# A change to a kernel

A Trainium2 kernel in raw Bass. Each change is traced through the code before it is run; then its result is given, and at the end why.

## The inputs

From the reference program:

~~~python
D_MODEL = 1024
BATCH = 1
SEQ = 256
DEPTH = 2
CHUNK = 64
N_A_LAYERS = DEPTH // 2
N_B_LAYERS = DEPTH - N_A_LAYERS
MLA_HEADS = 8
Q_LORA = 384
KV_LORA = 256
NOPE_DIM = 128
ROPE_DIM = 64
V_DIM = 128
ROPE_THETA = 10000.0
Q_BLOCK = 128
B_HEADS = 16
B_HEAD_DIM = 64
LEFT_CHUNKS = 8
BAND = (LEFT_CHUNKS + 1) * CHUNK
MAX_REL = 256
REL_TABLE = MAX_REL + CHUNK
D_FF = -(-8 * D_MODEL // (3 * 256)) * 256
EPS = 1e-6
DEPTH_2 = 1
HEAD_DIM = 64
N_HEADS_MOBA = 8
N_HEADS_SB = 8
MOBA_WIDTH = N_HEADS_MOBA * HEAD_DIM
SB_WIDTH = N_HEADS_SB * HEAD_DIM
N_BRANCHES = 2
IN_WIDTH = 3 * MOBA_WIDTH + 3 * SB_WIDTH + N_BRANCHES * D_MODEL
MOBA_BLOCK = 256
MOBA_TOPK = 3
MOBA_Q_CHUNK = 16
SB_Q_BLOCK = 128
D_FF_2 = 2816
CONV_WIDTH = 3
REL_BUCKETS = 32
REL_MAX_DIST = 128
NORM_EPS = 1e-6
NEG_INF = -1e30
_drawn_inputs = setup_inputs
def setup_inputs(seed=0):
    out = dict(first_inputs(seed))
    for name, value in second_inputs(seed + 1).items():
        if name != "x":
            out[name + "_2"] = value
    return out
def setup_inputs(seed=0):
    import zlib
    import numpy as np
    out = dict(_drawn_inputs(seed))
    spreads = {}
    factors = {'b_ada_2': 3.148, 'g_mix_2': 5.045, 'rel_bias_2': 3.852, 'g_ffn_2': 2.79, 'b_conv_2': 8.0}
    for name, (base, spread) in spreads.items():
        noise = np.random.default_rng([zlib.crc32(name.encode()), seed]).standard_normal(out[name].shape)
        drawn = base * np.exp(spread * noise) if base else spread * noise
        out[name] = __import__('jax').numpy.asarray(drawn.astype(out[name].dtype))
    for name, factor in factors.items():
        out[name] = (out[name] * factor).astype(out[name].dtype)
    return out
~~~

## The kernel

This version passes the check below. Parts that the changes do not touch are left out, as marked.

~~~python
import itertools
from contextlib import ExitStack
import numpy as np
import concourse.bass as bass
from concourse import mybir
F32 = mybir.dt.float32
F32R = mybir.dt.float32r
I32 = mybir.dt.int32
ALU = mybir.AluOpType
ACT = mybir.ActivationFunctionType
T = 256
P = 128
D = 1024
# ... lines 14 to 16 left out
RAW = 4
# ... lines 18 to 55 left out
        for at in range(start, start + n, PIECE):
# ... lines 57 to 68 left out
WEIGHTS = [i for i, p in enumerate(PIECES) if p[0] == "w"]
OF, COUNT = {}, {}
for _w, _i in enumerate(WEIGHTS):
    OF.setdefault(PIECES[_i][1], []).append(_w)
    COUNT[PIECES[_i][1]] = COUNT.get(PIECES[_i][1], 0) + PIECES[_i][3]
def _hi_parts(w):
    _, name, _, k = PIECES[WEIGHTS[w]]
    step = 4 if w < 2 or w in (OF["gu0"][2], OF["gu1"][2]) else 8 if name in FINE else 16
    return [(c, min(c + step, k)) for c in range(0, k, step)]
def _lo_parts(w):
    _, name, _, k = PIECES[WEIGHTS[w]]
    step = 4 if name in FINE else 16
    return [(c, min(c + step, k)) for c in range(0, k, step)]
def _used_up(name, t):
    return OF[name][-1] + 1 if t == COUNT[name] else OF[name][t // PIECE]
# ... lines 84 to 90 stand in the diff
    pairs = list(pairs)
    for i in range(-2, len(pairs)):
        now, nxt, new = ((pairs[j:j + 1] if j >= 0 else []) for j in (i, i + 1, i + 2))
        for p in nxt:
            yield "scale", p
        for p in new:
            yield "scores", p
        for p in now:
            yield "values", p
        for p in nxt:
            yield "turn", (p, 0)
        for p in now:
            yield "chunk", p
        for p in new:
            yield "exp", p
        for p in nxt:
            yield "turn", (p, 1)
def _stick_steps(pairs):
    pairs = list(pairs)
    for i in range(-2, len(pairs)):
        now, nxt, new = ((pairs[j:j + 1] if j >= 0 else []) for j in (i, i + 1, i + 2))
        for p in now:
            yield "values", p
        for p in new:
            yield "sticks", p
        for p in now:
            yield "chunk", p
        for p in nxt:
            yield "sums", p
            yield "stick", p
        for p in new:
            yield "keep", p
def _mixed(units, steps, paces, pair_at, chunk_name, per=1, after=AFTER):
    steps, ahead, at, made, credit = iter(steps), [], {}, set(), 0.0
    def peek():
        if not ahead:
            ahead.extend([s for s in [next(steps, None)] if s is not None])
        return ahead[0] if ahead else None
    def ready(n):
        name, i = ahead[0]
        if name in ("scores", "sticks"):
            need, tiles = pair_at(i), 5
        elif name == "turn":
            need, tiles = ("scale", i[0]), 3
        elif name == "values" and ("stick", i) in at:
            need, tiles = ("stick", i), 9
        else:
            need, tiles = (after[name][0], i), after[name][1]
        return need in at and n >= at[need] + tiles
    def taken(n):
        step = ahead.pop(0)
        at[step] = n
        if step[0] == "turn" and step[1][1] == 1:
            at["turn1", step[1][0]] = n
        if step[0] == "chunk":
            made.update(range(step[1] * per, (step[1] + 1) * per))
        return step
    for n, unit in enumerate(units):
        if unit[0] == chunk_name:
            while unit[1] // 8 not in made:
                peek()
                yield taken(n)
        yield unit
        at[unit] = n
        credit = min(credit + paces[unit[0]], 2.0)
        while peek() is not None and (credit >= 1 or ahead[0][0] in FREE) and ready(n):
            if ahead[0][0] not in FREE:
                credit -= 1
            yield taken(n)
    while peek() is not None:
        yield taken(len(units))
def _mla_used(step, i):
    return _used_up("mla", MLA_AT[step, 2 * i if step == "wuv" else i])
PACE0 = {"wuk": 0.72, "wuq": 0.84, "wuv": 0.2, "wo0": 0.26}
PAIR0 = (18, 18, 44, 44)
AFTER0 = {**AFTER, "exp": ("scores", 9), "scale": ("exp", 3), "values": ("turn1", 7), "chunk": ("values", 0)}
def _units(name):
    return [(name, t) for t in range(COUNT[name])]
# ... lines 169 to 180 stand in the diff
    def tick(self, *events):
        self.n += self.step
        for event in events:
            self.at[event] = self.n
        return self.sem
class Once:
    def __init__(self, e, counted):
        self.e, self.counted, self.reached = e, counted, {}
    def wait_ge(self, signal, event):
        if self.counted:
            self.reach(signal, signal.at[event])
    def wait_latest(self, signal):
        self.reach(signal, signal.n)
    def reach(self, signal, value):
        if value > self.reached.get(id(signal), 0):
# ... lines 196 to 198 left out
    def wait_ge(self, *_):
        return self
    def then_inc(self, sem, n):
        return self
    def matmul(self, *_, **__):
        return self
    def transpose(self, *_, **__):
        return self
    def activation(self, *_, **__):
        return self
# ... lines 209 to 228 left out
def build(nc, a):
    ctx = ExitStack()
    with ctx:
        def sb(name, shape, dt=F32, scope=ctx):
            return scope.enter_context(nc.sbuf_tensor("s_" + name, shape, dt))
# ... lines 234 to 238 left out
        def signal(name, step=1):
# ... lines 240 to 260 left out
        ident = sb("ident", [P, P])
# ... lines 262 to 268 left out
        banks = [ctx.enter_context(nc.psum_tensor(f"bank{i}", [P, 512], F32)) for i in range(8)]
# ... lines 270 to 273 left out
                self.oh, self.ol = out or (sb("oh" + tag, [P, 8, T], F32R, scope), sb("ol" + tag, [P, 8, T], F32R, scope))
# ... lines 275 to 298 left out
        with ExitStack() as scope:
            A1 = Att(scope, "1", 8, 8, (hh, hl), yb[:, 0:3, :].rearrange("p a b -> p (a b)").rearrange("p (a b) -> p a b", a=2))
# ... lines 301 to 303 left out
            A2 = Att(scope, "2", 8, 8)
            bias2 = sb("bias2", [P, 8, T], F32, scope)
        gates, gates2, cact = yb, adacc, adacc[:, 0:D]
        positions = a["xT"][:, FRONT + 8 * T:]
        squares_yg, new_yg, terms, new_term = tmps[:, 0:2, :], tmps[:, 2:4, :], tmps[:, 4:6, :], sqb[2]
        def col(name, j=0, n=1):
            at = COLS[name][0] + j
            return front[:, at:at + n] if at < NFIRST else cols[:, at:at + n]
        def tile_out(name, j):
# ... lines 313 to 318 stand in the diff
        S.x_in = signal("x_in", 16)
        S.pos_in = signal("pos_in", 16)
        S.relb_in, S.relm_in, S.c_in = signal("relb_in", 16), signal("relm_in", 16), signal("c_in", 16)
        S.raw_in = [signal(f"raw_in{i}", 16) for i in range(RAW)]
        S.first_in = [signal(f"first_in{i}", 16) for i in range(len(BLOCKS))]
        S.out_stored = signal("out_stored", 16)
        S.const = signal("const_made")
        S.bias = signal("bias_made")
        S.past = signal("past_only_made")
        S.gemm = signal("product_made")
        S.sums = signal("sums_made")
        S.attn = signal("attention_product_made")
        S.hi = signal("weight_high_made")
        S.xhi = signal("x_high_made")
        S.square = signal("squares_made")
        S.rms = signal("rms_made")
        S.act_out = signal("act_evicted")
        S.soft = signal("act_softmax_made")
        S.trig = signal("act_table_made")
        S.act_tmp = signal("act_tmp_made")
        S.lo = signal("weight_low_made")
        S.ada = signal("ada_product_made")
        S.mod = signal("modulation_made")
        S.xlo = signal("x_low_made")
        S.sqsum = signal("square_sum_made")
        S.cross = signal("cross_term_made")
        S.dve_out = signal("dve_evicted")
        S.resid = signal("residual_made")
        S.score = signal("biased_scores_made")
        S.rot = signal("rope_made")
        S.rot_k = signal("key_rope_made")
        S.swap = signal("rope_halves_swapped")
        S.rope_raw = signal("rope_rows_copied")
        S.swap_in = {event: signal(f"rope_halves_in_{event}", 16) for event in ("key", "query")}
        S.dve_tmp = signal("dve_tmp_made")
        S.result = signal("result_made")
        R_OF = {"x0": 0, "kv": 1, "q": 2, "y0": 0, "x1": 1, "z0": 2, "x2": 0, "y1": 1, "x3": 2, "z1": 0, "x4": 1,
                "x5": 2, "x6": 0}
        ACC_OF = {"x0": 0, "kv": 1, "q": 0, "y0": 1, "x1": 0, "z0": 1, "x2": 0, "y1": 1, "x3": 0, "z1": 1, "x5": 0,
# ... lines 358 to 360 left out
        bank_of = {}
        def sync_program(e, counted):
# ... lines 363 to 370 left out
            def swap_halves(to, src, event):
                q.wait_ge(S.rope_raw, event)
                for j in range(4):
                    e.dma_start(to[32 * j:32 * j + 32, :], src[32 * (j ^ 1):32 * (j ^ 1) + 32, :]).then_inc(
                        S.swap_in[event].tick("rows"), 16)
            for i, (kind, name, at, k) in enumerate(PIECES):
# ... lines 377 to 386 left out
                src = a[name][:, at * P * P:(at + k) * P * P].rearrange("a (p n) -> (a p) n", p=P)
                dst = raw[i % RAW]
                if i >= 2:
                    e.dma_start(dst[:, 0:k * P], src).then_inc(S.raw_in[i % RAW].tick(i), 16)
# ... lines 391 to 395 left out
                if i == last["wo0"] + RAW:
                    q.wait_ge(S.attn, ("o0", "values", 3))
# ... lines 398 to 400 left out
                if i == last["wo1"] + RAW:
                    q.wait_ge(S.score, ("o1", 7, 1))
# ... lines 403 to 407 left out
        def tensor_program(e, counted):
            q = Once(e, counted)
            freed = {}
            def take(b, signal, event):
                if b in freed:
                    q.wait_ge(*freed[b])
                freed[b] = (signal, event)
                return banks[b]
# ... lines 416 to 436 left out
            def first_lead(name, m, nk, xh, xl, made, bs, by):
# ... lines 438 to 440 left out
                for k in range(nk):
                    q.wait_ge(S.xhi, (made, k))
# ... lines 443 to 446 left out
                    q.wait_ge(S.xlo, (made, k))
# ... lines 448 to 458 left out
            def lead(name, m, nk, xh, xl, made, bs, by):
# ... lines 460 to 462 left out
                for k in range(nk):
                    q.wait_ge(S.xhi, (made, k))
# ... lines 465 to 473 left out
                    q.wait_ge(S.xlo, (made, k))
# ... lines 475 to 481 left out
            def tiles(name, n, m, nk, xh, xl, made, b, by, last=0, seven=None):
# ... lines 483 to 488 left out
                for j in range(m):
                    for k in range(nk):
                        q.wait_ge(S.xlo, (made, k))
# ... lines 492 to 508 left out
            def tokens(name, g, nk, xh, xl, made, bs, norm=None):
# ... lines 510 to 512 left out
                for k in range(nk):
                    q.wait_ge(S.xhi, (made, k))
                    for tb in range(2):
                        token_high(name, g, nk, xh, k, tb)
                    q.wait_ge(S.xlo, (made, k))
# ... lines 518 to 521 left out
            def sums(s, b, late=(), acc=2, columns=False):
                out = take(b, S.act_tmp, ("log", s))
                bank_of["sums", s] = b
                sq, first = sqacc[ACC_OF.get(s, 0)], True
# ... lines 526 to 529 left out
                if acc and s not in ("y0", "y1"):
                    summed()
                    for half in range(acc):
                        m = e.matmul(out[:, 0:T], ones[:, :], sq[:, half * T:(half + 1) * T], start=first, stop=True,
                                     skip_group_check=True)
                        first = False
                for i, src in late:
                    q.wait_ge(S.square, (s, i))
                    m = e.matmul(out[:, 0:T], ones[:, :], src, start=first, stop=True, skip_group_check=True)
                    first = False
# ... lines 540 to 548 left out
                m.then_inc(S.sums.tick(s), 1)
            def low_rank_sums(s, b):
# ... lines 551 to 557 left out
                m.then_inc(S.sums.tick(s), 1)
            def norm_columns(s, b):
# ... lines 560 to 565 left out
                m.then_inc(S.sums.tick((s, "columns")), 1)
            def keep_warm(n, b):
                if b in freed:
                    q.wait_ge(*freed[b])
                for _ in range(n):
                    e.matmul(banks[b][:, 0:P], ident[:, :], ones[:, :], start=True, stop=True, skip_group_check=True)
            def scores(s, p, parts, bs):
                pair_banks = []
                for a, b in enumerate(bs):
                    pair_banks.append(take(b, S.score, (s, p, a)))
                    bank_of[s, "scores", p, a] = b
                for i, heads in enumerate(parts):
                    last = i == len(parts) - 1
                    for blk, cols_, rows in ((0, slice(0, P), P), (1, slice(P, 384), T)):
                        for a, (x, y) in enumerate(heads):
                            m = e.matmul(pair_banks[a][:, cols_], x[:, blk * P:(blk + 1) * P], y[:, 0:rows],
                                         start=i == 0 and blk == 0, stop=last, skip_group_check=True)
                            if last and blk == 1:
                                m.then_inc(S.attn.tick((s, "scores", p, a)), 1)
            def turn(s, A, p, a, b):
                bank = take(b, S.soft, (s, "turned", p, a))
                bank_of[s, "turn", p, a] = b
                q.wait_ge(S.score, (s, p, "scaled", a))
# ... lines 589 to 596 stand in the diff
                for kb, keys in ((0, slice(0, T)), (1, slice(T, 384))):
                    for a in range(2):
                        v = A.V[:, kb, (2 * p + a) * dv:(2 * p + a + 1) * dv]
                        if dv == P:
                            out, first = bank[:, a * T + kb * P:(a + 1) * T], a == 0 and kb == 0
                        else:
                            out, first = bank[a * dv:(a + 1) * dv, kb * P:T], kb == 0
                        m = e.matmul(out, v, probs[:, a, keys], start=first, stop=kb == 1, skip_group_check=True)
                m.then_inc(S.attn.tick((s, "values", p)), 1)
            def out_chunk(name, t, xh, xl, made):
                k, j = t // 8, t % 8
                if k == 0 and j % 2 == 0:
                    take(j // 2, S.resid, (name, j + 1))
                    bank_of[name, j] = j // 2
                q.wait_ge(S.xlo, (made, "o", k))
# ... lines 612 to 624 left out
            for step, i in _order0():
                if step == "wuk":
# ... lines 627 to 630 left out
                    q.wait_ge(S.xlo, ("cq", k))
                    product("wuk", i, banks[bank_of["wuk", n - n % 2]][:, (n % 2) * T:(n % 2 + 1) * T], cqh, cql, k,
                            k == 0, k == 1, ("wuk", n - 1) if n % 2 == 1 and k == 1 else None)
                elif step == "wuq":
# ... lines 635 to 642 left out
                    q.wait_ge(S.xlo, ("cq", 2 + k))
# ... lines 644 to 683 left out
            def lead_dn(name, layer):
                take(0, S.resid, (name, 1))
                bank_of[name, 0] = 0
                for k in range(NF):
                    q.wait_ge(S.xlo, (f"p{layer}", k))
# ... lines 689 to 694 left out
            for g in range(2):
                tokens("wkv_v", g, 8, hh, hl, "h2", ((5, 6), (7, 0))[g], (None, "x2")[g])
            for n in (0, 2, 4, 6):
                tiles("wkv_k", n, 2, 8, hh, hl, "h2", (1, 2, 3, 5)[n // 2], S.dve_out)
            def half_parts(A, p):
                return [[(A.Q[lo:lo + 64, p, :], A.K[lo:lo + 64, p, :]) for lo in (0, 64)]]
            for step, i in _order1():
                if step == "wq1":
                    n, k = (i % 2, i // 2) if i < 16 else (i // 8, i % 8)
                    if i % 16 == 0:
                        take(i // 16, S.dve_out, ("wq1", n))
                        bank_of["wq1", n] = i // 16
                    q.wait_ge(S.xlo, ("qx", k))
                    product("wq1", i, banks[i // 16][:, (n % 2) * T:(n % 2 + 1) * T], qh, ql, k,
                            k == 0 and (i >= 16 or n == 0), k == 7,
                            ("wq1", n - 1) if n % 2 == 1 and k == 7 else None)
                elif step == "wo1":
                    out_chunk("wo1", i, A1.oh, A1.ol, "o1")
                elif step == "scores":
# ... lines 714 to 723 stand in the diff
            for b, last, signal_, of in ((5, new_yg, S.square, "yg"), (6, new_term, S.cross, "xy")):
                for j in (6, 7):
                    q.wait_ge(signal_, (of, j))
                    m = e.matmul(banks[b][:, 0:T], ones[:, :], last[:, j - 6, :], start=False, stop=j == 7,
                                 skip_group_check=True)
                m.then_inc(S.sums.tick(of), 1)
            keep_warm(13, 4)
            for g in range(2):
                tokens("win_v", g, 8, hh, hl, "h4", ((6, 5), (7, 0))[g])
            for n in (0, 2, 4, 6):
                tiles("win_k", n, 2, 8, hh, hl, "h4", (1, 2, 3, 5)[n // 2], S.act_out)
            for step, i in _order2():
                if step in ("win_q", "win_g"):
                    n, k = i // 8, i % 8
                    if n % 2 == 0 and k == 0:
                        bank_of[step, n] = n // 2 % 3
                        take(n // 2 % 3, S.act_out, (step, n))
                    q.wait_ge(S.xlo, ("h4", k))
                    product(step, i, banks[n // 2 % 3][:, (n % 2) * T:(n % 2 + 1) * T], hh, hl, k, k == 0, k == 7,
                            (step, n - 1) if n % 2 == 1 and k == 7 else None, (step, i) in HALVED)
                elif step == "scores":
                    q.wait_ge(S.act_out, ("win_k", i // 2 * 2))
                    q.wait_ge(S.act_out, ("win_q", i // 2 * 2))
# ... lines 747 to 749 left out
                elif step == "sticks":
                    q.wait_ge(S.act_out, ("win_k", i // 2 * 2))
                    q.wait_ge(S.act_out, ("win_q", i // 2 * 2))
# ... lines 753 to 760 left out
                    for a, (x, y) in enumerate(heads):
                        e.matmul(pair_banks[a][:, T:384], y[:, P:T], x[:, P:T], start=False, stop=True,
                                 skip_group_check=True).then_inc(S.attn.tick(("sticks", i, a)), 1)
                elif step == "sums":
                    for a in range(2):
                        bank, r = banks[bank_of["sticks", i, a]], A2.PT[i % 2][:, a, :]
                        q.wait_ge(S.past, ("keep", i, a))
# ... lines 768 to 770 left out
                        e.matmul(bank[:, T:384], tri[:, :], r[:, T:384], start=False, stop=True,
                                 skip_group_check=True).then_inc(S.attn.tick(("sums", i, a)), 1)
# ... lines 773 to 776 left out
            for n in range(8):
                bank_of["wbr", n] = (0, 1, 2, 3, 6, 7, 0, 1)[n]
                bank = take(bank_of["wbr", n], S.dve_tmp, ("gated", n))
                for b in range(2):
                    for k in range(4):
                        q.wait_ge(S.xlo, ("o2", "o", 4 * b + k))
# ... lines 783 to 787 left out
                tiles("wout", n, 2, 8, hh, hl, "mix", (6, 7)[n // 2 - 2], S.resid, seven=3 if n == 6 else None)
# ... lines 789 to 792 left out
                tiles("up2", n, 2, 8, hh, hl, "h5", (3, 4, 5, 6, 7, 1, 2)[n // 2 % 7], S.dve_out)
            take(0, S.resid, ("dn2", 0))
            bank_of["dn2", 0] = 0
            for k in range(NF):
                q.wait_ge(S.xlo, ("p2", k))
# ... lines 798 to 803 left out
        def scalar_program(e, counted):
            q = Once(e, counted)
            parts = [(w, i, c) for w in range(len(WEIGHTS)) for i, c in enumerate(_hi_parts(w))]
            def hi_part(limit):
# ... lines 808 to 812 left out
                if w < 2:
# ... lines 814 to 816 left out
                    src = first_w[:, chunk_, :]
                else:
                    q.wait_ge(S.raw_in[p % RAW], p)
                    src = raw[p % RAW][:, at]
                if w >= SPLIT:
                    q.wait_ge(S.gemm, ("used", w - SPLIT))
                e.activation(whi[w % SPLIT][:, at], src, ACT.Copy).then_inc(S.hi.tick((w, c0)), 1)
# ... lines 824 to 830 left out
            def square(s, i, src, into=None, freed=None):
# ... lines 832 to 839 left out
                e.activation(into, src, ACT.Square).then_inc(S.square.tick((s, i)), 1)
            def rms(s, w=T):
                bank = banks[bank_of["sums", s]]
                q.wait_ge(S.sums, s)
                q.wait_latest(S.rms)
                e.activation(logs[:, 0:w], bank[:, 0:w], ACT.Ln, scale=1.0 / NORM_OF.get(s, D),
                             bias=(gs2 if s in NORM_OF else epsc)[:, 0:1]).then_inc(S.act_tmp.tick(("log", s)), 1)
                q.wait_ge(S.act_tmp, ("log", s))
                e.activation(Rs[R_OF[s]][:, 0:w], logs[:, 0:w], ACT.Exp, scale=-0.5).then_inc(
# ... lines 849 to 851 left out
            def exps(s, A, p, scale):
                w = small[p % 3]
                for a in range(2):
                    q.wait_ge(S.score, (s, p, "least"))
                    sc = A.S[p % 2][:, a, :]
                    for blk, at in ((0, slice(0, P)), (1, slice(P, 384))):
                        i = 2 * a + blk
                        m = e.activation(sc[:, at], sc[:, at], ACT.Exp, scale=scale, bias=w[:, 4 + i:5 + i],
# ... lines 860 to 874 stand in the diff
                    q.wait_ge(S.gemm, (name, g))
                    to = V[:, tb, g * 512:(g + 1) * 512]
                    if R is None:
                        m = e.activation(to, bank[:, :], ACT.Copy)
                    else:
                        q.wait_latest(S.rms)
                        m = e.activation(to, bank[:, :], ACT.Copy, scale=R[:, T + tb:T + tb + 1])
                    m.then_inc(S.act_out.tick((name, g, tb)), 1)
            def pair_out(name, n, to, by=1.0):
                bank = banks[bank_of[name, n]]
                q.wait_ge(S.gemm, (name, n))
                e.activation(to(n), bank[:, 0:T], ACT.Copy, scale=by)
                e.activation(to(n + 1), bank[:, T:2 * T], ACT.Copy, scale=by).then_inc(S.act_out.tick((name, n)), 1)
# ... lines 888 to 904 left out
            def last_squares(s, j, src, into):
# ... lines 906 to 908 left out
                e.activation(sqb[into][:, j, :], src, ACT.Square).then_inc(S.square.tick((s, ("six", 3)[j])), 1)
# ... lines 910 to 917 left out
            def x_high(k):
                q.wait_ge(S.first_in[BLOCK_OF[k]], BLOCK_OF[k])
                e.activation(hh[:, k, :], x0[:, k, :], ACT.Copy, scale=col("pre0", k)).then_inc(S.xhi.tick(("h0", k)), 1)
# ... lines 921 to 931 left out
            def low_rank_high(f, n):
                e.activation(cqh[:, f, :], banks[bank_of["wa", n]][:, (f - n) * T:(f - n + 1) * T], ACT.Copy,
                             scale=col("gkv", f) if f < 2 else col("gq", f - 2)).then_inc(S.xhi.tick(("cq", f)), 1)
# ... lines 935 to 943 left out
            e.activation(sinb, tmp[2][:, :], ACT.Sin, scale=front[:, NFIRST:NFIRST + 1]).then_inc(S.trig.tick("sin"), 1)
# ... lines 945 to 947 left out
            e.activation(cosb, tmp[0][:, :], ACT.Sin, scale=-1.0, bias=epsc[:, 1:2]).then_inc(S.trig.tick("cos"), 1)
            hi_part(3)
            q.wait_ge(S.cols_in, "cols")
            bank_squares(0, pair(sqacc[1])).then_inc(S.square.tick(("kv", "all")), 1)
# ... lines 952 to 962 left out
            e.activation(A0.K[:, 8, :], banks[bank_of["wa", 5]][:, 0:T], ACT.Copy).then_inc(S.rope_raw.tick("key"), 1)
# ... lines 964 to 966 left out
            e.activation(A0.Q[:, 8:10, :], pair(banks[bank_of["wuq", 0]]), ACT.Copy).then_inc(S.rope_raw.tick("query"), 1)
# ... lines 968 to 972 left out
            for step, i in _order0():
# ... lines 974 to 981 left out
                elif step == "wuv":
                    if i == 0:
                        q.wait_ge(S.sums, ("kv", "columns"))
                        e.activation(Rs[1][:, T:T + 2], banks[bank_of["columns", "kv"]][:, 0:2], ACT.Copy).then_inc(
# ... lines 986 to 1003 left out
            def add_normed_high(s, made, gain, limit=0):
                for j in range(8):
# ... lines 1006 to 1008 left out
                    e.activation(hh[:, j, :], xT[:, j, :], ACT.Copy, scale=col(gain, j)).then_inc(
# ... lines 1010 to 1015 left out
            def swiglu(layer, s):
                g = f"gu{layer}"
                for n in range(NF):
                    hi_all(_used_up(g, 16 * (n + 1)) + SPLIT)
                    if n == 0:
                        hi_all(_used_up(g, 32) + SPLIT)
                        if layer == 1:
                            q.wait_ge(S.sums, s)
# ... lines 1024 to 1034 left out
            def swiglu_high(layer, n):
                q.wait_ge(S.dve_tmp, (f"gu{layer}", "prod", n))
                e.activation(ph[layer][:, n, :], tmp[3 + n % 3][:, :], ACT.Copy).then_inc(
                    S.xhi.tick((f"p{layer}", n)), 1)
            def new_squares(n, t):
                for j in (2 * n, 2 * n + 1) if n < 3 else (6,) if t == 160 else (7,):
                    e.activation(yg[:, j, :], tile_out("dn1", j), ACT.Copy, scale=col("fpost1", j)).then_inc(
# ... lines 1042 to 1077 left out
            for k in range(8):
                q.wait_ge(S.gemm, ("dn0", 6))
                e.activation(qh[:, k, :], xT[:, k, :], ACT.Copy, scale=col("pre1", k)).then_inc(S.xhi.tick(("qx", k)), 1)
# ... lines 1081 to 1089 left out
                    exps("o1", A1, i, 1.0)
# ... lines 1091 to 1110 left out
            e.activation(logs[:, 0:T], tmp[1][:, :], ACT.Ln, scale=1.0 / D, bias=epsc[:, 0:1]).then_inc(
                S.act_tmp.tick(("log", "x4")), 1)
            q.wait_ge(S.act_tmp, ("log", "x4"))
            e.activation(Rs[R_OF["x4"]][:, 0:T], logs[:, 0:T], ACT.Exp, scale=-0.5).then_inc(S.rms.tick("x4"), 1)
            def modulated_high(s, made, s0):
                for j in range(8):
                    q.wait_ge(S.dve_tmp, (made, j))
                    e.activation(hh[:, j, :], tmp[j % 7][:, :], ACT.Identity,
                                 bias=modv[:, s0 + j:s0 + j + 1]).then_inc(S.xhi.tick((made, j)), 1)
# ... lines 1120 to 1130 left out
            for step, i in _order2():
# ... lines 1132 to 1143 left out
                elif step == "sticks":
                    both = A2.S[i % 2]
                    q.wait_ge(S.attn, ("o2", "values", i - 2) if i >= 6 else ("o2", "turn", i - 2, 1))
                    for a in range(2):
                        bank = banks[bank_of["sticks", i, a]]
                        q.wait_ge(S.attn, ("sticks", i, a))
                        e.activation(both[:, a, :], bank[:, 0:384], ACT.Abs).then_inc(S.soft.tick(("abs", i, a)), 1)
                    q.wait_ge(S.soft, ("abs", i, 1))
                    e.activation(both[:, :, :], both[:, :, :], ACT.Exp, scale=-1.0).then_inc(
                        S.soft.tick(("small", i)), 1)
                    q.wait_ge(S.soft, ("small", i))
# ... lines 1155 to 1164 left out
            q.wait_ge(S.act_out, ("win_g", 14))
# ... lines 1166 to 1168 left out
            for n in range(8):
                hi_all(_used_up("wbr", 8 * n + 8) + SPLIT)
                q.wait_ge(S.dve_tmp, ("mix", n))
                e.activation(hh[:, n, :], tmp[n % 3][:, :], ACT.Copy).then_inc(S.xhi.tick(("mix", n)), 1)
            def x_pair_squares(s, i, ring):
                if i < 3:
                    q.wait_ge(S.resid, (s, 2 * i))
                    src = xT[:, 2 * i:2 * i + 2, :]
# ... lines 1177 to 1191 left out
            def gelu_high(n):
                q.wait_ge(S.dve_tmp, ("up2", "prod", n))
                e.activation(ph[2][:, n, :], tmp[3 + n % 3][:, :], ACT.Copy).then_inc(S.xhi.tick(("p2", n)), 1)
            hi_all(_used_up("up2", 16) + SPLIT)
            for n in range(NF):
                bank = banks[bank_of["up2", 2 * n]]
                q.wait_ge(S.gemm, ("up2", 2 * n))
                if n >= 3:
                    q.wait_ge(S.xlo, ("p2", n - 3))
                else:
                    q.wait_ge(S.xlo, ("h5", 7))
                e.activation(tmp[3 + n % 3][:, :], bank[:, 0:T], ACT.Identity, scale=col("cw2", n),
                             bias=col("cb", n)).then_inc(S.act_tmp.tick(("up2", "val", n)), 1)
                if n >= 3:
                    q.wait_ge(S.dve_tmp, ("up2", "prod", n - 3))
                e.activation(tmp[n % 3][:, :], bank[:, T:2 * T], ACT.Identity, scale=col("cw2", NF + n),
                             bias=col("cb", NF + n)).then_inc(S.act_tmp.tick(("up2", "gate", n)), 1)
                hi_all(_used_up("up2", 16 * (n + 1)) + SPLIT)
                q.wait_ge(S.dve_out, ("up2", 2 * n))
# ... lines 1211 to 1215 left out
            def result_scaled(j):
                e.activation(xT[:, j, :], xT[:, j, :], ACT.Copy, scale=col("gfin", j)).then_inc(
# ... lines 1218 to 1234 left out
        def vector_program(e, counted):
# ... lines 1236 to 1243 left out
            def lo_part(limit):
# ... lines 1245 to 1254 left out
                src = first_w[:, 4 * i + j, :] if i < 2 else raw[p % RAW][:, at]
                q.wait_ge(S.hi, (i, c[1] - 1))
                e.tensor_tensor(wlo[s][:, at], src, whi[s][:, at].bitcast(F32), ALU.subtract).then_inc(
# ... lines 1258 to 1262 left out
            def ada_product(i, at):
                q.wait_ge(S.raw_in[i % RAW], i)
                q.wait_ge(S.act_tmp, "cact")
                for half in range(2):
                    j = 2 * at + half
                    src = raw[i % RAW][:, half * D:(half + 1) * D]
# ... lines 1269 to 1275 left out
            def square_sum(s, i, src, w=2 * T):
# ... lines 1277 to 1281 left out
                e.tensor_tensor(acc, acc, src, ALU.add).then_inc(S.sqsum.tick((s, i), (s, "sum")), 1)
# ... lines 1283 to 1287 left out
            def low_scaled(src, gain, oh, ol, made, k):
                q.wait_ge(S.xhi, (made, k))
                e.scalar_tensor_tensor(out=ol, in0=src, scalar=gain, in1=oh.bitcast(F32), op0=ALU.mult,
                                       op1=ALU.subtract).then_inc(S.xlo.tick((made, k)), 1)
            def biased(s, A, p, bias, b_signal, b_event):
                w = small[p % 3]
                q.wait_ge(b_signal, b_event)
                if p >= 2:
                    q.wait_ge(S.attn, (s, "turn", p - 2, 1))
                for a in range(2):
                    bank, sc, added = banks[bank_of[s, "scores", p, a]], A.S[p % 2][:, a, :], bias(2 * p + a)
                    q.wait_ge(S.attn, (s, "scores", p, a))
                    e.tensor_tensor_reduce(out=sc[:, 0:P], in0=bank[:, 0:P], in1=added[:, P:T], scale=1.0,
                                           scalar=-3e38, op0=ALU.add, op1=ALU.max, accum_out=w[:, 2 * a:2 * a + 1])
                    e.tensor_tensor_reduce(out=sc[:, P:384], in0=bank[:, P:384], in1=added[:, 0:T], scale=1.0,
                                           scalar=-3e38, op0=ALU.add, op1=ALU.max,
                                           accum_out=w[:, 2 * a + 1:2 * a + 2]).then_inc(S.score.tick((s, p, a)), 1)
            def least(s, p, scale):
                w = small[p % 3]
                q.wait_ge(S.score, (s, p, 1))
                e.tensor_scalar(w[:, 4:8], w[:, 0:4], -scale, None, ALU.mult).then_inc(S.score.tick((s, p, "least")), 1)
            def normal(s, A, p):
                w = small[p % 3]
                q.wait_ge(S.soft, (s, "exp", p))
                e.reciprocal(w[:, 12:16], w[:, 8:12]).then_inc(S.score.tick((s, p, "inverse")), 1)
                q.wait_ge(S.score, (s, p, "inverse"))
                for a in range(2):
                    sc = A.S[p % 2][:, a, :]
                    for blk, at in ((0, slice(0, P)), (1, slice(P, 384))):
                        i = 2 * a + blk
# ... lines 1318 to 1327 stand in the diff
                bank = banks[bank_of[name, n]]
                q.wait_ge(S.gemm, (name, n))
                q.wait_ge(S.rms, s)
                for j in range(m):
                    src = bank[:, j * T:(j + 1) * T]
                    if by is None:
                        i = e.tensor_tensor(to(n + j), src, R[:, 0:T], ALU.mult)
                    else:
                        i = e.scalar_tensor_tensor(out=to(n + j), in0=src, scalar=by, in1=R[:, 0:T], op0=ALU.mult,
                                                   op1=ALU.mult)
                i.then_inc(S.dve_out.tick((name, n)), 1)
            def key_rope():
                to = A0.K[:, 8, :]
                q.wait_ge(S.trig, "cos")
                q.wait_ge(S.swap_in["key"], "rows")
                e.tensor_tensor(to, to, cosb, ALU.mult).then_inc(S.rot_k.tick("cosines", ("wa", 5)), 1)
                e.tensor_tensor(tmp[3][:, :], tmp[3][:, :], sinb, ALU.mult).then_inc(S.rot_k.tick("sines"), 1)
                q.wait_ge(S.rot_k, "sines")
                e.tensor_tensor(to, to, tmp[3][:, :], ALU.add).then_inc(S.rot_k.tick("turned"), 1)
            def key_rope_scaled():
                to = A0.K[:, 8, :]
                q.wait_ge(S.rot_k, "turned")
                q.wait_ge(S.rms, "x0")
                e.tensor_tensor(to, to, Rs[0][:, 0:T], ALU.mult).then_inc(S.rot_k.tick("k"), 1)
# ... lines 1352 to 1356 left out
            def query_rope(n):
                to, sw = A0.Q[:, 8 + n // 3:10 + n // 3, :], tmps[:, 5:7, :]
# ... lines 1359 to 1364 left out
                e.tensor_tensor(to, to if n == 0 else pair(banks[bank_of["wuq", n]]), cos2, ALU.mult).then_inc(S.dve_out.tick(("wuq", n)), 1)
# ... lines 1366 to 1368 left out
                e.tensor_tensor(to, to, sw, ALU.add).then_inc(S.rot.tick(("q", n // 6)), 1)
# ... lines 1370 to 1426 left out
            def low_rank_low(f, n, last=False):
                q.wait_ge(S.xhi, ("cq", {0: 1, 2: 3, 4: 4}[n]))
# ... lines 1429 to 1491 left out
            def swiglu(layer, s):
                g, R = f"gu{layer}", Rs[R_OF[s]]
                lo_all(_used_up(g, 32) + SPLIT)
                for n in range(NF):
# ... lines 1496 to 1498 left out
                    if n >= 3:
                        q.wait_ge(S.dve_tmp, (g, "prod", n - 3))
                        q.wait_ge(S.xlo, (f"p{layer}", n - 3))
# ... lines 1502 to 1524 left out
            def swiglu_low(layer, n):
                q.wait_ge(S.xhi, (f"p{layer}", n))
                e.tensor_tensor(pl[layer][:, n, :], tmp[3 + n % 3][:, :], ph[layer][:, n, :].bitcast(F32),
                                ALU.subtract).then_inc(S.xlo.tick((f"p{layer}", n)), 1)
            def cross_term(j, n, to, event):
                e.tensor_tensor(to, yg[:, j:j + n, :], xT[:, j:j + n, :], ALU.mult).then_inc(S.cross.tick(("xy", event)), 1)
            def new_terms(n):
# ... lines 1532 to 1535 left out
                if n > 0:
                    q.wait_ge(S.cross, ("xy", n))
                    e.tensor_tensor(terms, terms, new_term, ALU.add).then_inc(S.cross.tick(("xy", "pairs")), 1)
# ... lines 1539 to 1613 left out
            q.wait_ge(S.sums, "yg")
            e.tensor_tensor(total[:, :], banks[5][:, 0:T], R[:, 0:T], ALU.mult).then_inc(S.cross.tick("squared"), 1)
            q.wait_ge(S.sums, "xy")
# ... lines 1617 to 1635 left out
            def modulated(s, made, g0, s0, more=None):
                R = Rs[R_OF[s]]
                q.wait_ge(S.rms, s)
                q.wait_ge(S.mod, "gains" if g0 == 0 else "second gains")
# ... lines 1640 to 1686 left out
                        e.tensor_tensor(r, A2.S[i % 2][:, a, :], r, ALU.add).then_inc(S.dve_tmp.tick(("keep", i, a)), 1)
# ... lines 1688 to 1869 left out
def _host(i):
# ... lines 1871 to 1898 left out
    units = {"wuq": wuq.reshape(-1, P, P), "wuk": wuk.reshape(-1, P, P), "wuv": wuv.reshape(-1, P, P)}
# ... lines 1900 to 1906 left out
    o["wq1"] = _pieces(_lead(_tiles(f["b_w_q"][0]), 2))
    o["wo1"] = _pieces(_by_chunk(_tiles(f["b_w_o"][0])))
# ... lines 1909 to 1914 left out
    o["win_k"] = _pieces(_tiles(np.concatenate([ka, kb], axis=1)))
    o["win_q"] = _pieces(_tiles(np.concatenate([qa, qb], axis=1)))
    o["win_g"] = _pieces(_tiles(w[:, 3072:]))
    o["wbr"] = _pieces(np.stack([_tiles(f["w_br_moba_2"][0]), _tiles(f["w_br_sb_2"][0])], axis=1))
    o["wout"] = _pieces(_lead(_tiles(f["w_out_2"][0])))
# ... lines 1920 to 1939 left out
~~~

## The check

Each version is built for the chip and then run in the instruction-level simulator with its race detector on. The run must end, and the outputs must be finite and agree with the reference within bounds. A version can fail by a data race, a semaphore race, a deadlock, NaN or inf, wrong values, a read of memory that it has not written, or a refusal by the build. The simulator fills memory that was never written with NaN and refuses most reads of bytes that still belong to an earlier tile.

## Change 1, to the kernel above

~~~diff
--- before.py
+++ after.py
@@ -84,7 +84,7 @@
 AFTER = {"exp": ("scores", 5), "scale": ("exp", 4), "values": ("turn1", 3), "chunk": ("values", 2),
          "keep": ("sticks", 9), "sums": ("keep", 8), "stick": ("sums", 4)}
 HALVED = {("wo0", 36): (0,), ("gu0", 0): (1,), ("gu0", 4): (4,), ("gu0", 8): (4,), ("wkv_k", 0): (1,), ("wo1", 52): (0,), ("gu1", 0): (1,), ("gu1", 4): (2,),
-          ("gu1", 8): (1,), ("win_k", 0): (1,), ("win_g", 102): (0,), ("wbr", 0): (1,), ("wout", 0): (1,), ("up2", 0): (1,),
+          ("gu1", 8): (1,), ("win_k", 0): (1,), ("win_g", 86): (0,), ("wbr", 0): (1,), ("wout", 0): (1,), ("up2", 0): (1,),
           ("up2", 8): (1,)}
 FREE = ("scale", "exp", "chunk", "keep", "stick")
 def _soft_steps(pairs):
@@ -169,12 +169,36 @@
 def _order0():
     units = [(name, i // 2 if name == "wuv" else i) for name, i in MLA[4:] if name != "wuv" or i % 2 == 0] + _units("wo0")
     return _mixed(units, _soft_steps(range(4)), PACE0, lambda p: units[PAIR0[p]], "wo0", 2, AFTER0)
+BLOCKS1 = (21, 31, 41, 52, 62, 72, 83, 93, 106, 113)
+BLOCKS2 = (21, 31, 41, 52, 64, 81, 98, 115, 132, 147)
+def _in_blocks(units, blocks, pairs, soft):
+    plan = {}
+    def at(n, *steps):
+        plan.setdefault(n, []).extend(steps)
+    for c, n in enumerate(blocks):
+        if c < pairs:
+            at(n, ("scores" if c < soft else "sticks", c))
+        if 0 <= c - 2 < pairs:
+            at(n, ("values", c - 2))
+        if 0 <= c - 1 < soft:
+            at(n, ("turn", (c - 1, 0)), ("turn", (c - 1, 1)))
+        elif soft <= c - 1 < pairs:
+            at(n, ("sums", c - 1))
+            at(n + 4, ("stick", c - 1))
+        if 0 <= c - 2 < pairs:
+            at(n if c - 2 < soft else n + 2, ("chunk", c - 2))
+        if c < soft:
+            at(n + 5, ("exp", c))
+            at(n + 9, ("scale", c))
+        elif c < pairs:
+            at(n + 9, ("keep", c))
+    for n, unit in enumerate(units):
+        yield from plan.get(n, ())
+        yield unit
 def _order1():
-    return _mixed(_units("wq1") + _units("wo1"), _soft_steps(range(8)), {"wq1": 0.35, "wo1": 0.35},
-                  lambda p: ("wq1", 16 * (p // 2) + 15), "wo1")
+    return _in_blocks(_units("wq1") + _units("wo1"), BLOCKS1, 8, 8)
 def _order2():
-    return _mixed(_units("win_q") + _units("win_g"), itertools.chain(_soft_steps(range(4)), _stick_steps(range(4, 8))),
-                  {"win_q": 0.3, "win_g": 0.2}, lambda p: ("win_q", 16 * (p // 2) + 15), None)
+    return _in_blocks(_units("win_q") + _units("win_g"), BLOCKS2, 8, 4)
 class Signal:
     def __init__(self, sem, step=1):
         self.sem, self.step, self.n, self.at = sem, step, 0, {}
@@ -313,6 +337,9 @@
             if j == 7 and (name, "seven") in bank_of:
                 return banks[bank_of[name, "seven"]][:, 0:T]
             return banks[bank_of[name, j - j % 2]][:, (j % 2) * T:(j % 2 + 1) * T]
+        def values_out(s, p, n):
+            at = T if s == "o1" else 0
+            return banks[bank_of[s, "values", p]][:, at:at + n * T]
         def pair(bank):
             return bank[:, :].rearrange("p (a b) -> p a b", a=2)
         S.cols_in = signal("cols_in", 16)
@@ -589,8 +616,22 @@
                 for i in range(3):
                     m = e.transpose(bank[:, i * P:(i + 1) * P], A.S[p % 2][:, a, i * P:(i + 1) * P], ident[:, :])
                 m.then_inc(S.attn.tick((s, "turn", p, a)), 1)
-            def values(s, A, p, dv, probs, v_event, p_signal, p_event, b):
-                bank = take(b, S.xlo, (s, p))
+            def turn_both(s, A, p):
+                take(6, S.soft, (s, "turned", p, 1))
+                bank_of[s, "turn", p] = (6, 7)
+                if p >= 1:
+                    q.wait_ge(S.soft, (s, "turned", p - 1, 1))
+                else:
+                    take(7, S.xlo, (s, 0))
+                for i in range(6):
+                    a = i // 3
+                    q.wait_ge(S.score, (s, p, "scaled", a))
+                    m = e.transpose(banks[6 + i // 4][:, i % 4 * P:(i % 4 + 1) * P],
+                                    A.S[p % 2][:, a, i % 3 * P:(i % 3 + 1) * P], ident[:, :])
+                    if i % 3 == 2:
+                        m.then_inc(S.attn.tick((s, "turn", p, a)), 1)
+            def values(s, A, p, dv, probs, v_event, p_signal, p_event, b, at=0):
+                bank = take(b, S.xlo, (s, p))[:, at:512]
                 bank_of[s, "values", p] = b
                 q.wait_ge(S.act_out, v_event)
                 q.wait_ge(p_signal, p_event)
@@ -714,10 +755,10 @@
                     q.wait_ge(S.dve_out, ("wkv_k", i // 2 * 2))
                     q.wait_ge(S.dve_out, ("wq1", i // 2 * 2))
                     scores("o1", i, half_parts(A1, i), (4, 5))
-                elif step == "turn":
-                    turn("o1", A1, *i, 6 if i[0] < 2 else (5, 6)[i[1]])
+                elif step == "turn" and i[1] == 0:
+                    turn_both("o1", A1, i[0])
                 elif step == "values":
-                    values("o1", A1, i, 64, A1.PT[i % 2], ("wkv_v", i // 4, 1), S.soft, ("o1", "turned", i, 1), 7)
+                    values("o1", A1, i, 64, A1.PT[i % 2], ("wkv_v", i // 4, 1), S.soft, ("o1", "turned", i, 1), 7, T)
             sums("y1", 4, late=[(3, sqb[1][:, j, :]) for j in range(2)])
             keep_warm(8, 7)
             feed_forward(1, "h3", sqb[3])
@@ -860,15 +901,25 @@
                                          accum_out=w[:, 8 + i:9 + i])
                 m.then_inc(S.soft.tick((s, "exp", p)), 1)
             def turned(s, A, p, a):
-                bank = banks[bank_of[s, "turn", p, a]]
                 q.wait_ge(S.attn, (s, "turn", p, a))
                 if p >= 2:
                     q.wait_ge(S.attn, (s, "values", p - 2))
+                if (s, "turn", p) in bank_of:
+                    first, second = (banks[b] for b in bank_of[s, "turn", p])
+                    to = A.PT[p % 2][:, a, :]
+                    if a == 0:
+                        m = e.activation(to, first[:, 0:384], ACT.Copy)
+                    else:
+                        e.activation(to[:, 0:P], first[:, 384:512], ACT.Copy)
+                        m = e.activation(to[:, P:384], second[:, 0:T], ACT.Copy)
+                    m.then_inc(S.soft.tick((s, "turned", p, a)), 1)
+                    return
+                bank = banks[bank_of[s, "turn", p, a]]
                 e.activation(A.PT[p % 2][:, a, :], bank[:, 0:384], ACT.Copy).then_inc(S.soft.tick((s, "turned", p, a)), 1)
             def chunk(s, A, p, n):
-                bank = banks[bank_of[s, "values", p]]
+                bank = values_out(s, p, n)
                 q.wait_ge(S.attn, (s, "values", p))
-                e.activation(A.oh[:, n * p:n * (p + 1), :], bank[:, 0:n * T], ACT.Copy).then_inc(S.xhi.tick((s, p)), 1)
+                e.activation(A.oh[:, n * p:n * (p + 1), :], bank, ACT.Copy).then_inc(S.xhi.tick((s, p)), 1)
             def tokens_out(name, g, V, R=None):
                 for tb in range(2):
                     bank = banks[bank_of[name, g, tb]]
@@ -1318,10 +1369,9 @@
                         m = e.tensor_scalar(sc[:, at], sc[:, at], w[:, 12 + i:13 + i], None, ALU.mult)
                     m.then_inc(S.score.tick((s, p, "scaled", a)), 1)
             def chunk(s, A, p, n):
-                bank = banks[bank_of[s, "values", p]]
                 q.wait_ge(S.xhi, (s, p))
                 to = slice(n * p, n * (p + 1))
-                src = pair(bank) if n == 2 else bank[:, 0:T].rearrange("p (a b) -> p a b", a=1)
+                src = values_out(s, p, n).rearrange("p (a b) -> p a b", a=n)
                 e.tensor_tensor(A.ol[:, to, :], src, A.oh[:, to, :].bitcast(F32), ALU.subtract).then_inc(
                     S.xlo.tick((s, p), *((s, "o", c) for c in range(n * p, n * (p + 1)))), 1)
             def scaled_out(name, n, m, R, s, to, by=None):
~~~

### Trace

1. Hunks in diff order.
 - `HALVED`: the key `("win_g", 102)` becomes `("win_g", 86)`, which changes one split unit.
 - `_order1` and `_order2`: the schedule now comes from `_in_blocks` with `BLOCKS1` and `BLOCKS2`.
 - `values_out`: picks columns T to 2T of the values bank for "o1", and columns from 0 otherwise.
 - `turn_both`: six transposes for a pair, spread over banks 6 and 7. `values` gets an offset `at`.
 - Tensor loop of order 1: the turn uses `turn_both`, and values go to bank 7 at offset 256.
 - Scalar `turned`: a two-bank copy path. Both `chunk` helpers read through `values_out`.

2. Schedule, order 1. `_units("wq1")` gives 64 units (the loop indexes banks 0 to 3 by `i // 16`) and wo1 gives 64 more, so 128 in all. The first blocks are:
 - n=21: scores 0.
 - n=26: exp 0. n=30: scale 0.
 - n=31: scores 1, turn (0,0), turn (0,1). n=36: exp 1. n=40: scale 1.
 - n=41: scores 2, values 0, turn (1,0), turn (1,1), chunk 0.
 The last block, n=113, has values 7 and chunk 7. No planned index passes 127.

3. Does wo1 meet its chunks? wo1 row k starts at n = 64 + 8k, i.e. 64, 72, 80, ..., 120. Chunks 0 to 7 fall at 41, 52, 62, 72, 83, 93, 106, 113. At n=72 the plan steps come before the unit, and that unit needs only chunk 1. Row 3 at 88 needs the chunk from 72, and row 7 at 120 needs the one from 113. All are in time. Scores p need the wq1 pair finished at 16(p//2)+15: 15, 31, 47, 63, against scores at 21, 41, 62, 83. Closed.

4. Schedule, order 2. win_q has 64 units and win_g has 128 (its last pair is 14), so 192. The largest planned index is 147 + 2 for chunk 7, below 192. Stick scores 4 to 7 fall at 64, 81, 98, 115, after all of win_q. "keep" at n+9, sums in the next block, "stick" four units later and values one block later keep the order that the steps depend on. The banks of some of these steps are in left-out lines, so nothing further is settled there.

5. Shapes. The fp32 bank is 512 columns wide. Transposes i=0..3 use bank 6 columns 0:512, and i=4,5 use bank 7 columns 0:256. Head a=0 is i=0..2, bank 6 columns 0:384. Head a=1 is bank 6 columns 384:512 plus bank 7 columns 0:256. `turned` copies exactly these: 384, then 128 and 256. `values` with dv=64 writes `bank[a*64:..., kb*P:T]` of the slice from 256, so physical columns 256:512 and 384:512. `values_out("o1", p, 1)` is 256:512. These match, and ScalarE and VectorE may read PSUM. The 3-D view with a=n=1 fits `A.ol[:, p:p+1, :]`.

6. Has-written bits in bank 7. The Trainium skill's PSUM page says a starting matmul clears bits over the bank and the quadrants written, not data. The values group of a=0 is on rows 0:64 and that of a=1 on rows 64:128, each started at kb=0 and accumulated at kb=1 with no transpose between. The turn data below column 256 keeps its bytes. Closed.

7. Bank 6 between heads. The tick `(s, "turn", p, 0)` is attached at i=2. ScalarE then reads `first[:, 0:384]` after only that wait, while TensorE may issue i=3 into bank 6 columns 384:512. The bytes are disjoint, but bank and quadrants are the same, and no printed wait orders i=3 against the read. The same PSUM page calls simultaneous access of this kind a collision. This is a real exposure. Actual overlap depends on timing: i=3 follows at once if scaled a=1 is already there.

8. Bank 7 between turn p and chunk p-1. ScalarE runs turned (p,0), turned (p,1), then chunk p-1, and turned (p,1) waits for the last transpose. So chunk p-1's read follows all bank 7 transposes. The VectorE chunk waits on `S.xhi`. The next values waits on xlo of the earlier pair through `take`, and on `"turned", i, 1`. Bank 7 is ordered for p >= 1.

9. Bank 7 for p=0. At n=31 `turn_both` executes `take(7, S.xlo, (s, 0))`. `take` first waits on the old `freed[7]` and then stores `freed[7] = (S.xlo, ("o1", 0))`. Who meets this entry next? Between n=31 and values 0 at n=41, the wq1 units take bank 2 and scores 2 takes (4,5). Nothing replaces entry 7.

10. At n=41, `values("o1", A1, 0, ...)` begins with `bank = take(b, S.xlo, (s, p))`, b=7, p=0. `7 in freed` holds, so it runs `q.wait_ge(S.xlo, ("o1", 0))` before its first matmul. Who increments to that count? Only VectorE's `chunk`, through `S.xlo.tick((s, p), ...)`, after `q.wait_ge(S.xhi, (s, p))`. That event is ticked by ScalarE's `chunk` after `q.wait_ge(S.attn, (s, "values", p))`, and that is ticked by the last matmul of this same `values` call. The cycle is TensorE values 0 → xlo ("o1",0) → xhi ("o1",0) → attn ("o1","values",0) → TensorE values 0.

11. Can `Once` skip the wait? `reach` drops it only if TensorE already waited for an equal or higher xlo value. A higher value also lies at or behind the VectorE chunk of pair 0, so waiting for it would hang even earlier. The units so far wait on ("qx", k), needed from unit 0. Could another xlo increment fill the count? The value is the cumulative count at that tick, and the printed xlo ticks sit in VectorE's ordered stream, which cannot pass its own xhi wait. The wait is therefore emitted and cannot be met.

12. Weighing. The bank 6 overlap of step 7 comes slightly earlier in time, but it touches disjoint bytes and needs actual overlap or bank-level checking. The self-wait of step 10 holds on every schedule and stops TensorE at the first values of attention 1. The forecast is that the run does not end: a deadlock, with a PSUM bank conflict as the less likely first report.

Verdict before the run: it deadlocks (chance of passing: 3 in 100).

### Result

The version failed with a data race.

~~~text
PsumBankConflict: PSUM bank conflict (core 0): Activation READ(bank6) and the earlier PE WRITE(bank6) both use PSUM bank 6, partitions 0-31, and nothing orders them: the earlier instruction is PE instruction #2622 and engine Activation is only synchronized with PE instructions through #2621.
Prior Instruction I-2996 :  PE Matmult wait:S[biased_scores_made]>=30 out=[dt.float32@bank6_set+384:[[512, 128], [1, 128]]] in=[dt.float32@s_ident_set:[[128, 128], [1, 128]], dt.float32@s_S10_set+384:[[768, 128], [1, 128]]] start_tensor_calc=True stop_tensor_calc=True is_transpose=True tile_size=(128, 128) tile_position=(0, 0) 
Current Instruction I-8976 : ACT Activation wait:S[attention_product_made]>=25 out=[dt.float32@s_PT10_set:[[768, 128], [1, 384]]] in=[dt.float32@bank6_set:[[512, 128], [1, 384]], 0, 1, 0] func=ActivationFunctionType.Copy  update:S[act_softmax_made]++1
~~~

## Trying a fix

Step 7: #2622 is transpose `i=3`, into bank 6 from column 384; Activation's `>=25`, ticked at `i=2`, covers only #2621. The tick must follow `i=3`, bank 6's last write. Step 10's self-wait on `("o1", 0)` needs `"turned"` instead as bank 7's release for pair 0.

~~~diff
--- before.py
+++ after.py
@@ -623,5 +623,5 @@
                     q.wait_ge(S.soft, (s, "turned", p - 1, 1))
                 else:
-                    take(7, S.xlo, (s, 0))
+                    take(7, S.soft, (s, "turned", p, 1))
                 for i in range(6):
                     a = i // 3
@@ -629,6 +629,6 @@
                     m = e.transpose(banks[6 + i // 4][:, i % 4 * P:(i % 4 + 1) * P],
                                     A.S[p % 2][:, a, i % 3 * P:(i % 3 + 1) * P], ident[:, :])
-                    if i % 3 == 2:
-                        m.then_inc(S.attn.tick((s, "turn", p, a)), 1)
+                    if i in (3, 5):
+                        m.then_inc(S.attn.tick((s, "turn", p, i // 4)), 1)
             def values(s, A, p, dv, probs, v_event, p_signal, p_event, b, at=0):
                 bank = take(b, S.xlo, (s, p))[:, at:512]
~~~

The first copy now waits for every bank 6 transpose, while `i=4` and `i=5` touch only bank 7; the second waits for `i=5`. Values 0 now waits on a copy that depends only on earlier transposes, so the cycle is gone. There are still two ticks per pair, in the same order. The main remaining risk is the new schedule against left-out bank choices in order 2, where sticks now precede values. A pass is more likely than not. Chance of passing: 77 in 100.

The patched version passed the check.

The run confirms that both edits together pass the simulator's check; no run tested either alone, and the patched version was not run on a chip. The patch cures the conflict and gives up head 0's copy starting before head 1 is scaled. "The tick must follow `i=3`" is too strict: `i=3` could instead wait for head 0's copy, if that copy reads after `i=2`, as `take` made pairs 0 and 1 do before the change. The new release of bank 7 adds no wait, since `values` already awaited it. "Depends only on earlier transposes" leaves out the copy's place in ScalarE's own order.

## Why change 1 failed

The Trainium skill's PSUM page keeps two engines apart by bank and quadrant, not by bytes. Before the change, pairs 0 and 1 awaited head 0's copy through `take`, and later pairs put the heads in different banks. On a chip, overlapping accesses raise `PSUM_COLLISION` and mostly give the reader wrong data; how often they overlap was not run. For the second fault: a release event must not depend on the `take` that awaits it.

The trace in hindsight. Step 7 found the exact pair, and step 12 ranked it second because it "touches disjoint bytes and needs actual overlap or bank-level checking". That treated a check by bank, without simultaneous access or shared bytes, as the less likely case. The stated check includes a race detector, and step 7's own fact, that no wait orders i=3 against the copy, holds on every schedule. Program order also settled the ranking: turn (0,0) is planned at unit 31, values 0 at unit 41, and head 0's copy waits for the tick at `i=2`, not for values 0. TensorE stopping at values 0 does not hold that copy back, so the conflict is reported before the deadlock.

The self-wait of steps 9 to 11 follows from the code, but no run showed it, since the conflict stopped the simulation first. The patched version does not have it: bank 7's stored event for pair 0 is now the copy of head 1, which comes before values 0 and not after it. The schedule numbers in steps 2 to 4 recount correctly, as does the bank 7 ordering in step 8.

To carry over. When PE output for two consumers is packed into one PSUM bank, check that each read is ordered against every PE write to that bank and quadrant, whatever its columns: either the reader waits for the write, or the write waits for the reader. When forecasting the first report, rank an unordered pair above a later certain deadlock if neither of its accesses depends on the step that deadlocks.
